# A change to a kernel

A Trainium2 kernel in Tile. Each change is traced through the code before it is run; then its result is given, and at the end why.

## The inputs

From the reference program:

~~~python
D_MODEL = 1024
BATCH = 1
SEQ = 1024
DEPTH = 1
HGRN_EXPAND = 128
HGRN_WIDTH = D_MODEL
HGRN_HEADS = HGRN_WIDTH // HGRN_EXPAND
HGRN_HEAD_V = HGRN_WIDTH // HGRN_HEADS
HGRN_CHUNK = 16
POOL_WINDOWS = (2, 4, 8, 16)
POOL_GROUPS = len(POOL_WINDOWS)
POOL_WIDTH = D_MODEL
POOL_GROUP_DIM = POOL_WIDTH // POOL_GROUPS
D_FF = 4 * D_MODEL
IN_COLS = 4 * HGRN_WIDTH + POOL_WIDTH + 2 * D_MODEL
DEEPNORM_ALPHA = (2.0 * DEPTH) ** 0.25
DEEPNORM_BETA = (8.0 * DEPTH) ** -0.25
LN_EPS = 1e-5
RMS_EPS = 1e-6
kernel_name = "hgrn2_multiscale_pool_gated_hybrid_deepnorm"
_drawn_inputs = setup_inputs
def setup_inputs(seed: int = 0) -> dict:
    key = jax.random.key(seed)
    ks = jax.random.split(key, 15)
    f32 = jnp.float32
    nrm = lambda k, s: jax.random.normal(k, s, f32)
    return {
        "x": nrm(ks[0], (BATCH, SEQ, D_MODEL)),
        "w_in": nrm(ks[1], (DEPTH, D_MODEL, IN_COLS)) * D_MODEL ** -0.5,
        "lb_logits": nrm(ks[2], (DEPTH + 1, HGRN_WIDTH)) * 0.5,
        "hgrn_norm_g": 1.0 + 0.05 * nrm(ks[3], (DEPTH, HGRN_WIDTH)),
        "w_a": nrm(ks[4], (DEPTH, HGRN_WIDTH, D_MODEL)) * HGRN_WIDTH ** -0.5,
        "w_pool": nrm(ks[5], (DEPTH, POOL_GROUPS, POOL_GROUP_DIM, POOL_GROUP_DIM)) * POOL_GROUP_DIM ** -0.5,
        "pool_scale": 1.0 + 0.05 * nrm(ks[6], (DEPTH, POOL_WIDTH)),
        "w_out": nrm(ks[7], (DEPTH, D_MODEL, D_MODEL)) * (D_MODEL ** -0.5) * DEEPNORM_BETA,
        "ln1_g": 1.0 + 0.05 * nrm(ks[8], (DEPTH, D_MODEL)),
        "ln1_b": 0.02 * nrm(ks[9], (DEPTH, D_MODEL)),
        "w_up": nrm(ks[10], (DEPTH, D_MODEL, D_FF)) * D_MODEL ** -0.5,
        "w_down": nrm(ks[11], (DEPTH, D_FF, D_MODEL)) * (D_FF ** -0.5) * DEEPNORM_BETA,
        "ln2_g": 1.0 + 0.05 * nrm(ks[12], (DEPTH, D_MODEL)),
        "ln2_b": 0.02 * nrm(ks[13], (DEPTH, D_MODEL)),
    }
def setup_inputs(seed=0):
    import zlib
    import numpy as np
    out = dict(_drawn_inputs(seed))
    spreads = {}
    factors = {'lb_logits': 6.24, 'hgrn_norm_g': 8.0, 'pool_scale': 4.593, 'ln1_b': 2.727, 'ln2_b': 2.755}
    for name, (base, spread) in spreads.items():
        noise = np.random.default_rng([zlib.crc32(name.encode()), seed]).standard_normal(out[name].shape)
        drawn = base * np.exp(spread * noise) if base else spread * noise
        out[name] = __import__('jax').numpy.asarray(drawn.astype(out[name].dtype))
    for name, factor in factors.items():
        out[name] = (out[name] * factor).astype(out[name].dtype)
    return out
~~~

## The kernel

This version passes the check below. Parts that the changes do not touch are left out, as marked.

~~~python
import math
from contextlib import ExitStack, nullcontext
import concourse.bass as bass
import concourse.tile as tile
from concourse import mybir
from concourse.masks import make_identity
from concourse._compat import with_exitstack
F32 = mybir.dt.float32
F32R = mybir.dt.float32r
U32 = mybir.dt.uint32
AF = mybir.ActivationFunctionType
ALU = mybir.AluOpType
_TC = dict(schedule_with_timeline_sim=True)
P = 128
S = 1024
D = 1024
FF = 4096
KT = D // P
HEADS = 8
HALF = 512
CH = HALF // P
SUB = 16
NB = HALF // SUB
HALO = 16
LINE = 16
WINDOWS = (2, 4, 8, 16)
ALPHA = 2.0 ** 0.25
LN_EPS = 1e-5
RMS_EPS = 1e-6
QSCALE = float(P) ** -0.5
PSUM = bass.MemoryType.PSUM
@with_exitstack
def tile_hybrid_block(
    ctx: ExitStack,
    tc: tile.TileContext,
    x: bass.AP,
# ... lines 37 to 45 left out
    w_up: bass.AP,
    w_down: bass.AP,
    ln2_g: bass.AP,
    ln2_b: bass.AP,
    out: bass.AP,
):
    nc = tc.nc
    V, A, G, PE = nc.vector, nc.scalar, nc.gpsimd, nc.tensor
    x2, out2 = x[0], out[0]
    w_in, w_a, w_out, w_up, w_down, w_pool = (
        t[0] for t in (w_in, w_a, w_out, w_up, w_down, w_pool)
    )
    const = ctx.enter_context(tc.tile_pool(name="const", bufs=1))
    pp = ctx.enter_context(tc.tile_pool(name="pp", bufs=4, space=PSUM))
    hd = ctx.enter_context(tc.tile_pool(name="hd", bufs=1, space=bass.MemoryType.DRAM))
    stat = ctx.enter_context(tc.tile_pool(name="stat", bufs=1))
    pad = ctx.enter_context(tc.tile_pool(name="pad", bufs=1, side="right"))
    G.memset(pad.tile([P, 24], F32, name="pad_top"), 0.0)
    act_scope, rows_scope, w_scope = ExitStack(), ExitStack(), ExitStack()
    act = act_scope.enter_context(tc.tile_pool(name="act", bufs=42))
    rows = rows_scope.enter_context(tc.tile_pool(name="rows", bufs=8, side="right"))
    wp = w_scope.enter_context(tc.tile_pool(name="wp", bufs=3, side="right"))
    seq = [0]
    def nm(s):
        seq[0] += 1
        return f"{s}_{seq[0]}"
    def act_tile():
        return act.tile([P, HALF], F32R, tag="act", name=nm("act"))
    def ps_tile(tag="pj", bufs=4):
        return pp.tile([P, HALF], F32, tag=tag, name=nm("ps_" + tag), bufs=bufs)
    def f(t):
        return t.bitcast(F32)
    def load_weight(src, shape, pool=None, tag="", bufs=3, urgent=True):
        n = shape[0] * shape[1]
        pool = pool or wp
        with tc.high_priority() if urgent else nullcontext():
            raw = wp.tile([P, 1024], F32, tag="raw", name=nm("raw"), bufs=2)
            hi = pool.tile([P, 1024], F32R, tag=tag + "wh", name=nm("wh"), bufs=bufs)
            lo = pool.tile([P, 1024], F32R, tag=tag + "wl", name=nm("wl"), bufs=bufs)
            nc.sync.dma_start(out=raw[:, :n].rearrange("p (a b) -> p a b", b=shape[1]), in_=src)
            A.copy(hi[:, :n], raw[:, :n])
            V.tensor_sub(lo[:, :n], raw[:, :n], f(hi[:, :n]))
        return tuple(t[:, :n].rearrange("p (a b) -> p a b", b=shape[1]) for t in (hi, lo))
    def load_cols(src, c0, kt=KT, ncols=P, **kw):
        return load_weight(src[:, c0 : c0 + ncols].rearrange("(k p) c -> p k c", p=P), (kt, ncols), **kw)
    def load_rows(src, r0, **kw):
        return load_weight(src[r0 : r0 + P, :].rearrange("p (k c) -> p k c", c=HALF), (2, HALF), **kw)
    def mm3(ps, terms):
        n = len(terms)
        for i, (wh, wl, xh, xl) in enumerate(terms):
            PE.matmul(ps, wh, xh, start=i == 0, stop=False)
            PE.matmul(ps, wh, xl, start=False, stop=False)
            PE.matmul(ps, wl, xh, start=False, stop=i == n - 1)
    def split_act(src):
        hi, lo = act_tile(), act_tile()
        A.copy(hi, src)
        V.tensor_sub(lo, src, f(hi))
        return hi, lo
    ident = const.tile([P, P], F32, name="ident")
    make_identity(nc, ident)
    cmask = const.tile([P, P], F32, name="cmask")
# ... lines 107 to 111 left out
    eps_rms = const.tile([P, 1], F32, name="eps_rms")
    G.memset(eps_rms, RMS_EPS)
    eps_ln = const.tile([P, 1], F32, name="eps_ln")
    G.memset(eps_ln, LN_EPS)
    inv_n = const.tile([P, HALO], F32, name="inv_n")
    for i in range(HALO):
        G.memset(inv_n[:, i : i + 1], 1.0 / (i + 1))
    xh = [[None] * KT for _ in range(2)]
    xl = [[None] * KT for _ in range(2)]
    def split_x(u, rt, th, tl, step=CH, banks=False):
        for k in range(KT):
            th[u][k], tl[u][k] = act_tile(), act_tile()
        for c0 in range(0, CH, step):
            w = slice(c0 * P, (c0 + step) * P)
            for k in range(KT):
                ps = ps_tile("hg" if k % 2 and banks else "tr", 2)
                for c in range(c0, c0 + step):
                    PE.transpose(ps[:, c * P : (c + 1) * P], rt[c][:, k * P : (k + 1) * P], ident)
                A.copy(th[u][k][:, w], ps[:, w])
                V.tensor_sub(tl[u][k][:, w], ps[:, w], f(th[u][k][:, w]))
    rt = []
    for t in range(8):
        rt.append(rows.tile([P, D], F32, tag="rows", name=nm("xr")))
        nc.sync.dma_start(out=rt[t], in_=x2[t * P : (t + 1) * P, :])
        if t == 0:
            early = {D: load_cols(w_in, D, urgent=False)}
    split_x(0, rt[:CH], xh, xl, 2, True)
    early[0] = load_cols(w_in, 0, urgent=False)
    split_x(1, rt[CH:], xh, xl, CH, True)
    prm_r = f(act_tile())[0:32, 0:P]
    nc.sync.dma_start(out=prm_r[0:16, :], in_=lb_logits.rearrange("l (j p) -> (l j) p", p=P))
    nc.sync.dma_start(out=prm_r[16:24, :], in_=hgrn_norm_g[0].rearrange("(j p) -> j p", p=P))
    nc.sync.dma_start(out=prm_r[24:32, :], in_=pool_scale[0].rearrange("(j p) -> j p", p=P))
    prm = const.tile([P, 32], F32, name="prm")
    ps = ps_tile("tr", 2)
    PE.transpose(ps[:, 0:32], prm_r, ident[0:32, 0:32])
    V.tensor_copy(prm, ps[:, 0:32])
    g_col, pscale = prm[:, 16:24], prm[:, 24:32]
    lb = const.tile([P, 8], F32, name="lb")
    one_lb = const.tile([P, 8], F32, name="one_lb")
    e01 = const.tile([P, 16], F32, name="e01")
# ... lines 153 to 160 left out
    with tc.tile_pool(name="tmp", bufs=1, side="right") as tmp:
        starts = tmp.tile([P, NB, SUB], F32, name="starts")
        G.memset(starts, 0.0)
        G.memset(starts[:, :, 0:1], 1.0)
        att = [tmp.tile([P, CH, P], F32, name=f"att{i}") for i in range(2)]
        for t in att:
            G.memset(t, 0.0)
        def tt(tag, bufs=1):
            return tmp.tile([P, HALF], F32, tag=tag, name=nm(tag), bufs=bufs)
        def tw(tag, bufs=1):
            width = HALF + (HALO if tag == "sig" else 2 * HALO)
            return tmp.tile([P, width], F32, tag=tag, name=nm(tag), bufs=bufs)[:, : HALO + HALF]
        def small(tag, shape, bufs=2):
            n = math.prod(shape[1:])
            t = tmp.tile([P, max(n, LINE)], F32, tag=tag, name=nm(tag), bufs=bufs)[:, :n]
            return t if len(shape) == 2 else t.rearrange("p (a b) -> p a b", b=shape[2])
        def project(c0, evac):
            wh, wl = early[c0] if c0 in early else load_cols(w_in, c0)
            for u in range(2):
                ps = ps_tile()
                n = HALF // 2 if c0 == D and u == 0 else HALF
                for w in (slice(i, i + n) for i in range(0, HALF, n)):
                    mm3(ps[:, w], [(wh[:, k], wl[:, k], xh[u][k][:, w], xl[u][k][:, w]) for k in range(KT)])
                with tc.high_priority():
                    evac(u, ps)
        def head_inputs(h):
            fs, qs, og = [], [], []
            def ev_f(u, ps):
                t = tw("sig", 4)[:, :HALF]
                A.activation(t, ps, AF.Sigmoid)
                V.tensor_scalar(t, t, one_lb[:, h : h + 1], lb[:, h : h + 1], ALU.mult, ALU.add)
                fs.append(t)
            def ev_q(u, ps):
                t = tt("q", 3)
                A.activation(t, ps, AF.Sigmoid)
                V.scalar_tensor_tensor(t, ps, QSCALE, t, ALU.mult, ALU.mult)
                qs.append(t)
            def ev_og(u, ps):
                t = tt("og", 3)
                A.activation(t, ps, AF.Sigmoid)
                og.append(t)
            project(1 * D + h * P, ev_f)
            project(0 * D + h * P, ev_q)
            project(3 * D + h * P, ev_og)
            return fs, qs, og
        def pair_values(h):
            ws = [
                load_weight(
                    w_in[k4 * P : (k4 + 4) * P, 2 * D + h * P : 2 * D + (h + 2) * P].rearrange("(k p) c -> p k c", p=P),
# ... lines 210 to 214 left out
            for u in range(2):
                v = tmp.tile([P, CH, 2, P], F32, tag="v", name=nm("v"), bufs=3)
# ... lines 217 to 227 left out
        def blk(t):
            return t.rearrange("p (b s) -> p b s", s=SUB)
        def pair(t):
            return t.rearrange("p (b e s) -> p b e s", e=2, s=SUB)
        def half64(t, e):
            return t.rearrange("p (c e b s) -> p c e b s", e=2, b=2, s=2 * SUB)[:, :, e]
        def bc(a, shape):
            return a.unsqueeze(len(a.shape)).to_broadcast(shape)
        def hgrn(h, u, ft, q, v, og, state):
# ... lines 237 to 242 left out
            T = small("T", [P, NB])
# ... lines 244 to 277 left out
            q64 = tmp.tile([P, CH, 2, 32], F32, tag="q64", name=nm("q64"))
            k64 = tmp.tile([P, CH, 2, 32], F32, tag="k64", name=nm("k64"))
# ... lines 280 to 288 left out
            pt = ps_tile("tr", 2)
# ... lines 290 to 293 left out
            ds = ps_tile("hg", 2)
# ... lines 295 to 304 left out
            sc = ps_tile("hg", 2)
# ... lines 306 to 327 left out
            o = ps_tile("hg", 2)
# ... lines 329 to 345 left out
            pt = ps_tile("tr", 2)
# ... lines 347 to 351 left out
        def apply_w_a(hp, parts):
            ws = [load_rows(w_a, (hp + i) * P) for i in range(2)]
            for j in range(8):
                if m[j] is None:
                    m[j] = rows.tile([P, S], F32, tag="rows", name=nm("m"))
# ... lines 357 to 370 left out
        parts = {}
# ... lines 372 to 388 left out
                def ev_pv(u, ps):
                    t = tw("sig", 4)
                    if u == 0:
                        G.memset(t[:, 0:HALO], 0.0)
                    else:
                        G.tensor_copy(t[:, 0:HALO], pv[i][0][:, HALF:])
                    A.copy(t[:, HALO:], ps)
                    pv[i][u] = t
# ... lines 397 to 401 left out
        for g, win in enumerate(WINDOWS):
# ... lines 403 to 405 left out
            for u in range(2):
                for i in range(2):
                    cur = pv[i][u]
                    for lev in range(g + 1):
                        s = 1 << lev
                        nx = tw("tA" if lev % 2 == 0 else "tC")
                        lo = 2 * s - 1
                        V.tensor_add(nx[:, lo:], cur[:, lo:], cur[:, lo - s : HALO + HALF - s])
                        cur = nx
                    pd = tt("tD")
# ... lines 416 to 419 left out
                    hl = tmp.tile([P, 2, HALF], F32R, tag="v", name=nm("pl"), bufs=3)
                    hi, lo = hl[:, 0], hl[:, 1]
                    A.copy(hi, pd)
                    V.tensor_sub(lo, pd, f(hi))
                    pl[u][i] = (hi, lo)
            wph, wpl = load_cols(w_pool[g], 0, kt=2, ncols=256)
            for i in range(2):
                j = 2 * g + i
                gb = [None, None]
                def ev_gb(u, ps):
                    gb[u] = tt("og", 3)
                    A.activation(gb[u], ps, AF.Sigmoid)
                def ev_ga(u, ps):
                    t = tt("tE")
                    A.activation(t, ps, AF.Sigmoid)
                    mu = m[j][:, u * HALF : (u + 1) * HALF]
                    V.tensor_mul(mu, mu, t)
                project(6 * D + j * P, ev_gb)
                project(5 * D + j * P, ev_ga)
                for u in range(2):
                    ps = ps_tile()
                    mm3(ps, [
                        (wph[:, c, i * P : (i + 1) * P], wpl[:, c, i * P : (i + 1) * P], *pl[u][c])
                        for c in range(2)
                    ])
                    V.scalar_tensor_tensor(gb[u], ps, pscale[:, j : j + 1], gb[u], ALU.mult, ALU.mult)
                    mu = m[j][:, u * HALF : (u + 1) * HALF]
                    V.tensor_add(mu, mu, gb[u])
                    merged[u][j] = split_act(mu)
    def stats(t, cc, st):
        V.bn_stats(st[:, cc], t[:, cc * HALF : (cc + 1) * HALF])
    def layer_norm(t, st, gamma, beta, fast=0):
        mv = stat.tile([P, 4], F32, tag="lmv", name=nm("lmv"), bufs=4)
        mean, rstd = mv[:, 0:1], mv[:, 2:3]
        V.bn_aggr(mv[:, 0:2], st)
        A.activation(rstd, mv[:, 1:2], AF.Sqrt, bias=eps_ln)
        if fast:
            parts = [slice(i, i + D // fast) for i in range(0, D, D // fast)]
            for w in parts:
                V.scalar_tensor_tensor(t[:, w], t[:, w], mean, gamma[:, w], ALU.subtract, ALU.mult)
            V.reciprocal(rstd, rstd)
            for w in parts:
                V.scalar_tensor_tensor(t[:, w], t[:, w], rstd, beta[:, w], ALU.mult, ALU.add)
            return
        V.reciprocal(rstd, rstd)
        V.tensor_scalar(mv[:, 3:4], mean, rstd, -1.0, ALU.mult, ALU.mult)
        A.activation(t, t, AF.Identity, bias=mv[:, 3:4], scale=rstd)
        V.tensor_mul(t, t, gamma)
        G.tensor_add(t, t, beta)
    def stat_tile():
        return stat.tile([P, 2, 6], F32, tag="lst", name=nm("lst"), bufs=8)
    def ln_params(pool, **srcs):
        out = []
        for name, src in srcs.items():
            out.append(pool.tile([P, D], F32, tag="ln_" + name, name="ln_" + name))
            nc.scalar.dma_start(out=out[-1], in_=src.to_broadcast([P, D]))
        return out
    NP = FF // P // 2
    hid = [[hd.tile([P, HALF], F32, tag=f"h{i}_{s}", name=f"h{i}_{s}") for s in range(7)] for i in range(NP)]
    xd = [hd.tile([P, D], F32, tag=f"x{t}", name=f"x{t}") for t in range(8)]
    r = [None] * 8
    xc = {name: [None] * CH for name in ("a11", "a12", "a22", "s1", "s2", "s3", "s4")}
    xf = {name: [None] * CH for name in ("a11", "a12")}
    def split(src, tile_of):
        hi, lo = tile_of(), tile_of()
        A.copy(hi, src)
        V.tensor_sub(lo, src, f(hi))
        return hi, lo
    def transposed(u, k):
        ps = ps_tile("tr", 2)
        for c in range(CH):
            PE.transpose(ps[:, c * P : (c + 1) * P], r[u * CH + c][:, k * P : (k + 1) * P], ident)
        return ps
    def first_tokens():
        for k in range(KT):
            name, kp = ("a11", "a12")[k // CH], k % CH
            ps = transposed(0, k)
            xc[name][kp] = split(ps, act_tile)
            xf[name][kp] = f(act_tile())
            A.copy(xf[name][kp], ps)
    def second_tokens():
        s1 = []
        for kp in range(CH):
            ps = transposed(1, kp)
            a21 = f(act_tile())
            A.copy(a21, ps)
            ps = transposed(1, kp + CH)
            xc["a22"][kp] = split(ps, xx_tile)
            s1.append(f(act_tile()))
            V.tensor_add(s1[kp], a21, ps)
            V.tensor_sub(a21, xf["a11"][kp], a21)
            xc["s3"][kp] = split(a21, xx_tile)
            s2 = xf["a11"][kp]
            V.tensor_sub(s2, s1[kp], s2)
            xc["s2"][kp] = split(s2, act_tile)
            V.tensor_sub(xf["a12"][kp], xf["a12"][kp], s2)
        for kp in range(CH):
            xc["s1"][kp] = split(s1[kp], act_tile)
        for kp in range(CH):
            xc["s4"][kp] = split(xf["a12"][kp], act_tile)
    xx = act_scope.enter_context(tc.tile_pool(name="xx", bufs=1, reuse_waits="tile"))
    n_x = [0]
    def xx_tile():
        n_x[0] += 1
        return act_tile() if n_x[0] > 15 else xx.tile([P, HALF], F32R, tag="x", name=nm("x"), bufs=15)
    with tc.tile_pool(name="wo", bufs=1, side="right", reuse_waits="tile") as mp:
        moving = dict(pool=mp, tag="m", bufs=2)
        st1 = [None] * 8
        for cc in range(2):
            wo = []
            for k2 in range(0, KT, 2):
                hi, lo = load_weight(
                    w_out[k2 * P : (k2 + 2) * P, cc * HALF : (cc + 1) * HALF].rearrange("(k p) c -> p k c", p=P),
                    (2, HALF), **({} if (cc * 8 + k2) // 2 in (0, 1, 2, 5, 6, 7) else moving),
                )
                for k in range(2):
                    wo.append((hi[:, k], lo[:, k]))
            if cc == 0:
                g1, b1 = ln_params(mp, g1=ln1_g, b1=ln1_b)
            for t in range(8):
                u, c = divmod(t, CH)
                if cc == 0:
                    r[t] = rows.tile([P, D], F32, tag="rows", name=nm("r"))
                    st1[t] = stat_tile()
                    nc.sync.dma_start(out=r[t], in_=x2[t * P : (t + 1) * P, :])
                ps = ps_tile()
                w = slice(c * P, (c + 1) * P)
                mm3(ps, [(merged[u][k][0][:, w], merged[u][k][1][:, w], *wo[k]) for k in range(KT)])
                rc = r[t][:, cc * HALF : (cc + 1) * HALF]
                V.scalar_tensor_tensor(rc, rc, ALPHA, ps, ALU.mult, ALU.add)
                stats(r[t], cc, st1[t])
                if cc == 1:
                    layer_norm(r[t], st1[t], g1, b1, 2 if c >= CH - 2 else 0)
                    nc.sync.dma_start(out=xd[t], in_=r[t])
                    if t == CH - 1:
                        first_tokens()
        second_tokens()
    w_scope.close()
    rows_scope.close()
    first_w = ctx.enter_context(tc.tile_pool(name="fw", bufs=1, side="right", reuse_waits="tile"))
    def down_rows(pool, b, g):
        raw = pool.tile([P, 4, D], F32, tag="draw", name=nm("draw"), bufs=2)
        r0 = (b * M + g * 2) * 2 * P
        for k in range(0, 4, 2):
            nc.sync.dma_start(
                out=raw[:, k : k + 2], in_=w_down[r0 + k * P : r0 + (k + 2) * P, :].rearrange("(k p) c -> p k c", p=P)
            )
        v = raw.rearrange("p (g s) (n c) -> p g s n c", s=2, n=2)
        return [v[:, :, s, n] for s in range(2) for n in range(2)]
    M = 4
    with tc.tile_pool(name="up", bufs=1, side="right", reuse_waits="tile") as up:
        def c_tile():
            return up.tile([P, HALF], F32, tag="c", name=nm("c"), bufs=8)
        def w_raw(i):
            raw = []
            for kh in range(2):
                t = up.tile([P, CH, 2, P], F32, tag="raw", name=nm("raw"), bufs=2)
                nc.sync.dma_start(
                    out=t.rearrange("p k n c -> p k (n c)"),
                    in_=w_up[kh * HALF : (kh + 1) * HALF, i * 2 * P : (i + 1) * 2 * P].rearrange("(k p) c -> p k c", p=P),
                )
                raw += [t[:, :, 0], t[:, :, 1]]
            return raw
        def w_part(src):
            return split(src, lambda: up.tile([P, CH, P], F32R, tag="w", name=nm("w"), bufs=14))
        def w_diff(a, b):
            t = up.tile([P, CH, P], F32, tag="t", name=nm("t"), bufs=3)
            V.tensor_sub(t, a, b)
            return t
        def prod(ps, w, name, first):
            wh, wl = w
            for k, (th, tl) in enumerate(xc[name]):
                PE.matmul(ps, wh[:, k], th, start=first and k == 0, stop=False, skip_group_check=True)
                PE.matmul(ps, wh[:, k], tl, start=False, stop=False, skip_group_check=True)
                PE.matmul(ps, wl[:, k], th, start=False, stop=k == CH - 1, skip_group_check=True)
        def copied(ps):
            t = c_tile()
            A.copy(t, ps)
            return t
        def added(a, ps):
            V.tensor_add(a, a, ps)
            return a
        def relu2(t, src):
            A.activation(t, src, AF.Relu)
            A.activation(t, t, AF.Square)
            return t
        for i in range(NP):
            b11, b12, b21, b22 = w_raw(i)
            pa, pc, pz = ps_tile(), ps_tile(), ps_tile("hg", 2)
            with tc.high_priority() if i < 2 else nullcontext():
                w1, w2 = w_part(b11), w_part(b21)
            prod(pa, w1, "a11", True)
            c11 = copied(pa)
            prod(pc, w2, "a12", True)
            if i == NP - 2:
                ws0 = [down_rows(first_w, 0, g) for g in range(2)]
            t1 = w_diff(b12, b11)
            t2 = w_diff(b22, t1)
            prod(pa, w_part(t2), "s2", False)
            h11 = relu2(added(c11, pc), c11)
            c21 = copied(pa)
            prod(pz, w_part(w_diff(b22, b12)), "s3", True)
            c22 = copied(pz)
            prod(pa, w_part(t1), "s1", False)
            V.tensor_sub(t2, b21, t2)
            prod(pz, w_part(t2), "a22", False)
            h22 = relu2(added(c22, pa), c22)
            prod(pa, w_part(b22), "s4", False)
            h21 = relu2(added(c21, pz), c21)
            h12 = relu2(c_tile(), pa)
            def put(slot, t):
                nc.sync.dma_start(out=hid[i][slot], in_=t)
            s1 = c_tile()
            V.tensor_add(s1, h21, h22)
            put(4, s1)
            put(3, h22)
            V.tensor_sub(h21, h11, h21)
            put(5, h21)
            put(0, h11)
            s2 = c_tile()
            V.tensor_sub(s2, s1, h11)
            put(2, s2)
            s4 = c_tile()
            V.tensor_sub(s4, h12, s2)
            put(1, h12)
            put(6, s4)
    act_scope.close()
    with (
        tc.tile_pool(name="dn", bufs=1, reuse_waits="tile") as dn,
        tc.tile_pool(name="dr", bufs=1, side="right", reuse_waits="tile") as dr,
    ):
        def d_tile(tag, bufs, dt=F32):
            return (dn if tag == "dt" else dr).tile([P, 2, HALF], dt, tag=tag, name=nm(tag), bufs=bufs)
        def d_split(src, tag):
            return split(src, lambda: d_tile(tag, 8, F32R))
        def d_diff(a, b):
            t = d_tile("dt", 5)
            V.tensor_sub(t, a, b)
            return t
        touched = set()
        def add_to(t, n, ps):
            y = r[t][:, n * HALF : (n + 1) * HALF]
            if (t, n) not in touched:
                V.scalar_tensor_tensor(y, y, ALPHA, ps, ALU.mult, ALU.add)
                touched.add((t, n))
            else:
                V.tensor_add(y, y, ps)
        steps = (
            ("p1", 0, 1, True, (0, 0)), ("p6", 2, 1, False, (1, 0)), ("p7", 5, 0, True, (1, 1)),
            ("p4", 3, 0, False, (1, 0)), ("p5", 4, 1, False, (1, 1)), ("p2", 1, 0, True, (0, 0)),
            ("p3", 6, 1, False, (0, 1)),
        )
        NBLK = NP // M
        for b in range(NBLK):
            banks = [
                [ps_tile() for _ in range(CH)],
                [ps_tile(tag, 2) for tag in ("hg", "hg", "tr", "tr")],
            ]
            if b % 2:
                banks.reverse()
            ws = [down_rows(dn if b % 2 else first_w, b, g) for g in range(2)] if b else ws0
            if b == 0:
                for t in range(8):
                    r[t] = dn.tile([P, D], F32, tag="y", name=nm("y"), bufs=8)
                    nc.gpsimd.dma_start(out=r[t], in_=xd[t])
            t1, t2 = [None] * 2, [None] * 2
            for name, slot, chain, fresh, (u, nh) in steps:
                ops = []
                for g in range(2):
                    hf = d_tile("hf", 3)
                    for p in range(2):
                        nc.sync.dma_start(out=hf[:, p], in_=hid[b * M + g * 2 + p][slot])
                    hp = d_split(hf, "dh")
                    b11, b12, b21, b22 = ws[g]
                    if name == "p6":
                        t1[g] = d_diff(b12, b11)
                        t2[g] = d_diff(b22, t1[g])
                    elif name == "p4":
                        V.tensor_sub(t2[g], b21, t2[g])
                    src = dict(p1=b11, p2=b21, p6=t2[g], p5=t1[g], p4=t2[g], p3=b22).get(name)
                    if name == "p7":
                        src = d_diff(b22, b12)
                    ops.append((*hp, *d_split(src, "dw")))
                last = b == NBLK - 1
                if last and name == "p1":
                    g2, b2 = ln_params(dn, g2=ln2_g, b2=ln2_b)
                for c in range(CH):
                    ps = banks[1 - chain][c]
                    w = slice(c * P, (c + 1) * P)
                    for n in range(M):
                        hh, hl, wh, wl = (t[:, n % 2] for t in ops[n // 2])
                        PE.matmul(ps, hh[:, w], wh, start=fresh and n == 0, stop=False, skip_group_check=True)
                        PE.matmul(ps, hh[:, w], wl, start=False, stop=False, skip_group_check=True)
                        PE.matmul(ps, hl[:, w], wh, start=False, stop=n == M - 1, skip_group_check=True)
                    t = u * CH + c
                    add_to(t, nh, ps)
                    if last and name in ("p5", "p3"):
                        st = stat_tile()
                        for cc in range(2):
                            stats(r[t], cc, st)
                        layer_norm(r[t], st, g2, b2, 2 if t == CH - 1 else 1)
                        for q, eng in enumerate((nc.sync, nc.scalar) if t == CH - 1 else (nc.sync,)):
                            w = slice(q * HALF, (q + 1) * HALF if t == CH - 1 else D)
                            eng.dma_start(out=out2[t * P : (t + 1) * P, w], in_=r[t][:, w])
_INS = [
    "x", "w_in", "lb_logits", "hgrn_norm_g", "w_a", "w_pool", "pool_scale", "w_out",
    "ln1_g", "ln1_b", "w_up", "w_down", "ln2_g", "ln2_b",
]
_OUTS = [((1, 1024, 1024), "float32")]
def kernel(**inputs):
    import numpy as _np
    import concourse.bacc as _bacc
    import concourse.tile as _tile
    from concourse import mybir as _mybir
    from concourse.bass_utils import run_bass_kernel_spmd as _run
    nc = _bacc.Bacc("TRN2", target_bir_lowering=False, num_devices=1)
    arrays, args = {}, []
    for name in _INS:
        a = _np.ascontiguousarray(inputs[name])
        arrays[f"in_{name}_dram"] = a
        args.append(nc.dram_tensor(f"in_{name}_dram", a.shape, _mybir.dt.from_np(a.dtype), kind="ExternalInput").ap())
    for i, (shape, dtype) in enumerate(_OUTS):
        dt = _mybir.dt.from_np(_np.dtype(dtype))
        args.append(nc.dram_tensor(f"out_{i}_dram", shape, dt, kind="ExternalOutput").ap())
    with _tile.TileContext(nc, **_TC) as tc:
        tile_hybrid_block(tc, *args)
    r = _run(nc, [arrays], core_ids=[0])
# ... lines 747 to 749 left out
~~~

## The check

Each version is built for the chip and then run in the instruction-level simulator with its race detector on. The run must end, and the outputs must be finite and agree with the reference within bounds. A version can fail by a data race, a semaphore race, a deadlock, NaN or inf, wrong values, a read of memory that it has not written, or a refusal by the build. The simulator fills memory that was never written with NaN and refuses most reads of bytes that still belong to an earlier tile. Tile gives a tile its slot at its first write; tiles of one tag take their slots in the order in which the code first writes them, while other ready work may be reordered; a deadlock over slots is found when the kernel is built.

## Change 1, to the kernel above

~~~diff
--- before.py
+++ after.py
@@ -61,8 +61,8 @@
     stat = ctx.enter_context(tc.tile_pool(name="stat", bufs=1))
     pad = ctx.enter_context(tc.tile_pool(name="pad", bufs=1, side="right"))
     G.memset(pad.tile([P, 24], F32, name="pad_top"), 0.0)
-    act_scope, rows_scope, w_scope = ExitStack(), ExitStack(), ExitStack()
-    act = act_scope.enter_context(tc.tile_pool(name="act", bufs=42))
+    rows_scope, w_scope = ExitStack(), ExitStack()
+    act = ctx.enter_context(tc.tile_pool(name="act", bufs=21))
     rows = rows_scope.enter_context(tc.tile_pool(name="rows", bufs=8, side="right"))
     wp = w_scope.enter_context(tc.tile_pool(name="wp", bufs=3, side="right"))
     seq = [0]
@@ -70,7 +70,7 @@
         seq[0] += 1
         return f"{s}_{seq[0]}"
     def act_tile():
-        return act.tile([P, HALF], F32R, tag="act", name=nm("act"))
+        return act.tile([P, 2, HALF], F32R, tag="act", name=nm("act"))
     def ps_tile(tag="pj", bufs=4):
         return pp.tile([P, HALF], F32, tag=tag, name=nm("ps_" + tag), bufs=bufs)
     def f(t):
@@ -97,7 +97,8 @@
             PE.matmul(ps, wh, xl, start=False, stop=False)
             PE.matmul(ps, wl, xh, start=False, stop=i == n - 1)
     def split_act(src):
-        hi, lo = act_tile(), act_tile()
+        t = act_tile()
+        hi, lo = t[:, 0], t[:, 1]
         A.copy(hi, src)
         V.tensor_sub(lo, src, f(hi))
         return hi, lo
@@ -120,7 +121,8 @@
     xl = [[None] * KT for _ in range(2)]
     def split_x(u, rt, th, tl, step=CH, banks=False):
         for k in range(KT):
-            th[u][k], tl[u][k] = act_tile(), act_tile()
+            t = act_tile()
+            th[u][k], tl[u][k] = t[:, 0], t[:, 1]
         for c0 in range(0, CH, step):
             w = slice(c0 * P, (c0 + step) * P)
             for k in range(KT):
@@ -138,7 +140,7 @@
     split_x(0, rt[:CH], xh, xl, 2, True)
     early[0] = load_cols(w_in, 0, urgent=False)
     split_x(1, rt[CH:], xh, xl, CH, True)
-    prm_r = f(act_tile())[0:32, 0:P]
+    prm_r = f(act_tile())[0:32, 0, 0:P]
     nc.sync.dma_start(out=prm_r[0:16, :], in_=lb_logits.rearrange("l (j p) -> (l j) p", p=P))
     nc.sync.dma_start(out=prm_r[16:24, :], in_=hgrn_norm_g[0].rearrange("(j p) -> j p", p=P))
     nc.sync.dma_start(out=prm_r[24:32, :], in_=pool_scale[0].rearrange("(j p) -> j p", p=P))
@@ -478,50 +480,47 @@
     hid = [[hd.tile([P, HALF], F32, tag=f"h{i}_{s}", name=f"h{i}_{s}") for s in range(7)] for i in range(NP)]
     xd = [hd.tile([P, D], F32, tag=f"x{t}", name=f"x{t}") for t in range(8)]
     r = [None] * 8
-    xc = {name: [None] * CH for name in ("a11", "a12", "a22", "s1", "s2", "s3", "s4")}
-    xf = {name: [None] * CH for name in ("a11", "a12")}
+    xx = ctx.enter_context(tc.tile_pool(name="xx", bufs=8))
+    xp = {name: [None] * CH for name in ("a11", "a12", "a22", "s1", "s2", "s3", "s4")}
+    def xx_tile():
+        return xx.tile([P, 2, HALF], F32R, tag="x", name=nm("x"))
     def split(src, tile_of):
         hi, lo = tile_of(), tile_of()
         A.copy(hi, src)
         V.tensor_sub(lo, src, f(hi))
         return hi, lo
+    def split_into(t, src):
+        A.copy(t[:, 0], src)
+        V.tensor_sub(t[:, 1], src, f(t[:, 0]))
     def transposed(u, k):
         ps = ps_tile("tr", 2)
         for c in range(CH):
             PE.transpose(ps[:, c * P : (c + 1) * P], r[u * CH + c][:, k * P : (k + 1) * P], ident)
         return ps
     def first_tokens():
-        for k in range(KT):
-            name, kp = ("a11", "a12")[k // CH], k % CH
-            ps = transposed(0, k)
-            xc[name][kp] = split(ps, act_tile)
-            xf[name][kp] = f(act_tile())
-            A.copy(xf[name][kp], ps)
+        for kp in range(CH):
+            xp["s4"][kp] = act_tile()
+            for i, name in enumerate(("a11", "a12")):
+                ps = transposed(0, i * CH + kp)
+                xp[name][kp] = xx_tile()
+                A.copy(f(xp["s4"][kp])[:, i], ps)
+                split_into(xp[name][kp], ps)
     def second_tokens():
-        s1 = []
+        s1, s2, s3, s4 = (xp[name] for name in ("s1", "s2", "s3", "s4"))
         for kp in range(CH):
-            ps = transposed(1, kp)
-            a21 = f(act_tile())
-            A.copy(a21, ps)
+            s3[kp], s1[kp], s2[kp], xp["a22"][kp] = (act_tile() for _ in range(4))
+            a11, a12, a21 = f(s4[kp])[:, 0], f(s4[kp])[:, 1], f(s3[kp])[:, 1]
+            A.copy(a21, transposed(1, kp))
             ps = transposed(1, kp + CH)
-            xc["a22"][kp] = split(ps, xx_tile)
-            s1.append(f(act_tile()))
-            V.tensor_add(s1[kp], a21, ps)
-            V.tensor_sub(a21, xf["a11"][kp], a21)
-            xc["s3"][kp] = split(a21, xx_tile)
-            s2 = xf["a11"][kp]
-            V.tensor_sub(s2, s1[kp], s2)
-            xc["s2"][kp] = split(s2, act_tile)
-            V.tensor_sub(xf["a12"][kp], xf["a12"][kp], s2)
-        for kp in range(CH):
-            xc["s1"][kp] = split(s1[kp], act_tile)
-        for kp in range(CH):
-            xc["s4"][kp] = split(xf["a12"][kp], act_tile)
-    xx = act_scope.enter_context(tc.tile_pool(name="xx", bufs=1, reuse_waits="tile"))
-    n_x = [0]
-    def xx_tile():
-        n_x[0] += 1
-        return act_tile() if n_x[0] > 15 else xx.tile([P, HALF], F32R, tag="x", name=nm("x"), bufs=15)
+            V.tensor_add(f(s1[kp])[:, 1], a21, ps)
+            split_into(xp["a22"][kp], ps)
+            V.tensor_sub(f(s2[kp])[:, 1], f(s1[kp])[:, 1], a11)
+            V.tensor_sub(a21, a11, a21)
+            V.tensor_sub(a12, a12, f(s2[kp])[:, 1])
+            split_into(s2[kp], f(s2[kp])[:, 1])
+        for t in (s3, s1, s4):
+            for kp in range(CH):
+                split_into(t[kp], f(t[kp])[:, 1])
     with tc.tile_pool(name="wo", bufs=1, side="right", reuse_waits="tile") as mp:
         moving = dict(pool=mp, tag="m", bufs=2)
         st1 = [None] * 8
@@ -556,17 +555,17 @@
         second_tokens()
     w_scope.close()
     rows_scope.close()
-    first_w = ctx.enter_context(tc.tile_pool(name="fw", bufs=1, side="right", reuse_waits="tile"))
-    def down_rows(pool, b, g):
-        raw = pool.tile([P, 4, D], F32, tag="draw", name=nm("draw"), bufs=2)
-        r0 = (b * M + g * 2) * 2 * P
-        for k in range(0, 4, 2):
-            nc.sync.dma_start(
-                out=raw[:, k : k + 2], in_=w_down[r0 + k * P : r0 + (k + 2) * P, :].rearrange("(k p) c -> p k c", p=P)
-            )
-        v = raw.rearrange("p (g s) (n c) -> p g s n c", s=2, n=2)
-        return [v[:, :, s, n] for s in range(2) for n in range(2)]
+    fw = ctx.enter_context(tc.tile_pool(name="fw", bufs=1, reuse_waits="tile"))
     M = 4
+    def down_rows(pool, b):
+        out = []
+        rows_of = w_down[b * M * 2 * P : (b + 1) * M * 2 * P, :].rearrange("(n s p) c -> s p n c", s=2, p=P)
+        for s in range(2):
+            t = pool.tile([P, M, D], F32, tag="draw", name=nm("draw"), bufs=2)
+            for n in range(0, M, 2):
+                nc.sync.dma_start(out=t[:, n : n + 2], in_=rows_of[s][:, n : n + 2])
+            out.append(t)
+        return out
     with tc.tile_pool(name="up", bufs=1, side="right", reuse_waits="tile") as up:
         def c_tile():
             return up.tile([P, HALF], F32, tag="c", name=nm("c"), bufs=8)
@@ -588,7 +587,8 @@
             return t
         def prod(ps, w, name, first):
             wh, wl = w
-            for k, (th, tl) in enumerate(xc[name]):
+            for k in range(CH):
+                th, tl = xp[name][k][:, 0], xp[name][k][:, 1]
                 PE.matmul(ps, wh[:, k], th, start=first and k == 0, stop=False, skip_group_check=True)
                 PE.matmul(ps, wh[:, k], tl, start=False, stop=False, skip_group_check=True)
                 PE.matmul(ps, wl[:, k], th, start=False, stop=k == CH - 1, skip_group_check=True)
@@ -612,7 +612,7 @@
             c11 = copied(pa)
             prod(pc, w2, "a12", True)
             if i == NP - 2:
-                ws0 = [down_rows(first_w, 0, g) for g in range(2)]
+                ws0 = down_rows(fw, 0)
             t1 = w_diff(b12, b11)
             t2 = w_diff(b22, t1)
             prod(pa, w_part(t2), "s2", False)
@@ -643,19 +643,15 @@
             V.tensor_sub(s4, h12, s2)
             put(1, h12)
             put(6, s4)
-    act_scope.close()
-    with (
-        tc.tile_pool(name="dn", bufs=1, reuse_waits="tile") as dn,
-        tc.tile_pool(name="dr", bufs=1, side="right", reuse_waits="tile") as dr,
-    ):
-        def d_tile(tag, bufs, dt=F32):
-            return (dn if tag == "dt" else dr).tile([P, 2, HALF], dt, tag=tag, name=nm(tag), bufs=bufs)
-        def d_split(src, tag):
-            return split(src, lambda: d_tile(tag, 8, F32R))
-        def d_diff(a, b):
-            t = d_tile("dt", 5)
-            V.tensor_sub(t, a, b)
-            return t
+        def ring(n, tile_of):
+            ts = [tile_of() for _ in range(n)]
+            i = [0]
+            def take():
+                i[0] += 1
+                return ts[(i[0] - 1) % n]
+            return take
+        dh, dw = ring(8, act_tile), ring(8, act_tile)
+        dt = ring(5, act_tile)
         touched = set()
         def add_to(t, n, ps):
             y = r[t][:, n * HALF : (n + 1) * HALF]
@@ -664,63 +660,83 @@
                 touched.add((t, n))
             else:
                 V.tensor_add(y, y, ps)
+        def quarters(ws, g):
+            return [ws[s][:, g * 2 : g * 2 + 2, n * HALF : (n + 1) * HALF] for s in range(2) for n in range(2)]
+        def diff(a, b):
+            t = f(dt())
+            V.tensor_sub(t, a, b)
+            return t
         steps = (
             ("p1", 0, 1, True, (0, 0)), ("p6", 2, 1, False, (1, 0)), ("p7", 5, 0, True, (1, 1)),
-            ("p4", 3, 0, False, (1, 0)), ("p5", 4, 1, False, (1, 1)), ("p2", 1, 0, True, (0, 0)),
-            ("p3", 6, 1, False, (0, 1)),
+            ("p4", 3, 0, False, (1, 0)), ("p5", 4, 1, False, (1, 1)), ("p3", 6, 1, False, (0, 1)),
+            ("p2", 1, 0, True, (0, 0)),
         )
         NBLK = NP // M
-        for b in range(NBLK):
-            banks = [
-                [ps_tile() for _ in range(CH)],
-                [ps_tile(tag, 2) for tag in ("hg", "hg", "tr", "tr")],
-            ]
-            if b % 2:
-                banks.reverse()
-            ws = [down_rows(dn if b % 2 else first_w, b, g) for g in range(2)] if b else ws0
-            if b == 0:
-                for t in range(8):
-                    r[t] = dn.tile([P, D], F32, tag="y", name=nm("y"), bufs=8)
-                    nc.gpsimd.dma_start(out=r[t], in_=xd[t])
-            t1, t2 = [None] * 2, [None] * 2
-            for name, slot, chain, fresh, (u, nh) in steps:
-                ops = []
-                for g in range(2):
-                    hf = d_tile("hf", 3)
-                    for p in range(2):
-                        nc.sync.dma_start(out=hf[:, p], in_=hid[b * M + g * 2 + p][slot])
-                    hp = d_split(hf, "dh")
-                    b11, b12, b21, b22 = ws[g]
-                    if name == "p6":
-                        t1[g] = d_diff(b12, b11)
-                        t2[g] = d_diff(b22, t1[g])
-                    elif name == "p4":
-                        V.tensor_sub(t2[g], b21, t2[g])
-                    src = dict(p1=b11, p2=b21, p6=t2[g], p5=t1[g], p4=t2[g], p3=b22).get(name)
-                    if name == "p7":
-                        src = d_diff(b22, b12)
-                    ops.append((*hp, *d_split(src, "dw")))
-                last = b == NBLK - 1
-                if last and name == "p1":
-                    g2, b2 = ln_params(dn, g2=ln2_g, b2=ln2_b)
-                for c in range(CH):
-                    ps = banks[1 - chain][c]
-                    w = slice(c * P, (c + 1) * P)
-                    for n in range(M):
-                        hh, hl, wh, wl = (t[:, n % 2] for t in ops[n // 2])
-                        PE.matmul(ps, hh[:, w], wh, start=fresh and n == 0, stop=False, skip_group_check=True)
-                        PE.matmul(ps, hh[:, w], wl, start=False, stop=False, skip_group_check=True)
-                        PE.matmul(ps, hl[:, w], wh, start=False, stop=n == M - 1, skip_group_check=True)
-                    t = u * CH + c
-                    add_to(t, nh, ps)
-                    if last and name in ("p5", "p3"):
-                        st = stat_tile()
-                        for cc in range(2):
-                            stats(r[t], cc, st)
-                        layer_norm(r[t], st, g2, b2, 2 if t == CH - 1 else 1)
-                        for q, eng in enumerate((nc.sync, nc.scalar) if t == CH - 1 else (nc.sync,)):
-                            w = slice(q * HALF, (q + 1) * HALF if t == CH - 1 else D)
-                            eng.dma_start(out=out2[t * P : (t + 1) * P, w], in_=r[t][:, w])
+        banks = [[ps_tile() for _ in range(CH)], [ps_tile(tag, 2) for tag in ("hg", "hg", "tr", "tr")]]
+        ws = ws0
+        t1, t2 = [None] * 2, [None] * 2
+        def step(b, name, slot, chain, fresh, u, nh, hf_tile):
+            ops = []
+            for g in range(2):
+                hf = hf_tile()
+                for p in range(2):
+                    nc.sync.dma_start(out=hf[:, p], in_=hid[b * M + g * 2 + p][slot])
+                b11, b12, b21, b22 = quarters(ws, g)
+                if name == "p6":
+                    t1[g] = diff(b12, b11)
+                    t2[g] = diff(b22, t1[g])
+                elif name == "p4":
+                    V.tensor_sub(t2[g], b21, t2[g])
+                src = dict(p1=b11, p2=b21, p6=t2[g], p5=t1[g], p4=t2[g], p3=b22).get(name)
+                if name == "p7":
+                    src = diff(b22, b12)
+                ops.append((*split(hf, dh), *split(src, dw)))
+            for c in range(CH):
+                ps = banks[1 - chain][c]
+                w = slice(c * P, (c + 1) * P)
+                for n in range(M):
+                    hh, hl, wh, wl = (t[:, n % 2] for t in ops[n // 2])
+                    PE.matmul(ps, hh[:, w], wh, start=fresh and n == 0, stop=False, skip_group_check=True)
+                    PE.matmul(ps, hh[:, w], wl, start=False, stop=False, skip_group_check=True)
+                    PE.matmul(ps, hl[:, w], wh, start=False, stop=n == M - 1, skip_group_check=True)
+                yield c, ps
+        def load_y(u):
+            for t in range(u * CH, u * CH + CH):
+                r[t] = f(xx_tile()).rearrange("p a b -> p (a b)")
+                nc.gpsimd.dma_start(out=r[t], in_=xd[t])
+        name, slot, chain, fresh, (u, nh) = steps[0]
+        done = list(step(0, name, slot, chain, fresh, u, nh, lambda: up.tile([P, 2, HALF], F32, tag="raw", name=nm("hf"), bufs=2)))
+        load_y(0)
+        for c, ps in done:
+            add_to(c, nh, ps)
+        load_y(1)
+    dr = ctx.enter_context(tc.tile_pool(name="dr", bufs=1, side="right", reuse_waits="tile"))
+    for b in range(NBLK):
+        if b:
+            ws = ws_nxt
+        last = b == NBLK - 1
+        for i, (name, slot, chain, fresh, (u, nh)) in enumerate(steps):
+            if b == 0 and i == 0:
+                continue
+            if i == 2 and not last:
+                ws_nxt = down_rows(fw if b % 2 else dr, b + 1)
+            if i == 2 and last:
+                g2, b2 = ln_params(dr, g2=ln2_g, b2=ln2_b)
+            for c, ps in step(b, name, slot, chain, fresh, u, nh, lambda: dr.tile([P, 2, HALF], F32, tag="hf", name=nm("hf"), bufs=3)):
+                t = u * CH + c
+                add_to(t, nh, ps)
+                if last and name == "p3":
+                    st1[t] = stat_tile()
+                    stats(r[t], 1, st1[t])
+                if last and name in ("p5", "p2"):
+                    if name == "p5":
+                        st1[t] = stat_tile()
+                        stats(r[t], 1, st1[t])
+                    stats(r[t], 0, st1[t])
+                    layer_norm(r[t], st1[t], g2, b2, 2 if t == CH - 1 else 1)
+                    for q, eng in enumerate((nc.sync, nc.scalar) if t == CH - 1 else (nc.sync,)):
+                        w = slice(q * HALF, (q + 1) * HALF if t == CH - 1 else D)
+                        eng.dma_start(out=out2[t * P : (t + 1) * P, w], in_=r[t][:, w])
 _INS = [
     "x", "w_in", "lb_logits", "hgrn_norm_g", "w_a", "w_pool", "pool_scale", "w_out",
     "ln1_g", "ln1_b", "w_up", "w_down", "ln2_g", "ln2_b",
~~~

### Trace

1. Hunks in order.
- Pools: `act` goes from 42 slots of 2 KiB to 21 of `[P, 2, HALF]`, 4 KiB, and lives in `ctx`.
- `split_act`, `split_x`, `prm_r`: hi/lo become halves 0 and 1 of one tile.
- `xx`: 8 slots of 4 KiB. `xp` replaces `xc`/`xf`; `first_tokens` and `second_tokens` are rewritten with in-place splits.
- `fw` moves left; `down_rows` loads by s, two `[P, M, D]` tiles per block.
- `prod` reads `xp`; `ws0 = down_rows(fw, 0)`.
- Down phase: rings `dh` 8, `dw` 8, `dt` 5 over `act` tiles; p3 goes before p2; banks are taken once; block 0's p1 runs inside `up`; y sits in `xx`; later weights alternate between `dr` and `fw`.

2. Act slots, first half. `split_x` takes 16, `prm_r` a 17th that dies after its transpose. The merged pairs number 16, so at most 5 fit while x lives. Does the sixth pair deadlock? `merged[u][j] = split_act(mu)` only reads `m[j]`; the later `project` calls do not read merged. The splits can wait until the last projection frees x. The old ring had the same 10 half-slots spare. Closed.

3. Token tiles. `first_tokens` takes 4 act (`xp["s4"]`) and 8 `xx` (a11, a12). `second_tokens` takes 4 per kp, 16 in all. That is 20 of 21 once merged is read, and the merged matmuls precede `second_tokens` in code and need none of them. Closed.

4. In-place values. For kp=0: s4 holds a11 in half 0 and a12 in half 1; s3 half 1 holds a21. s1 half 1 = a21+a22. s2 half 1 = s1−a11. Then a21 becomes a11−a21, and a12 becomes a12−s2. Does a split destroy a source early? `split_into(s2[kp], ...)` copies half 1 into half 0, then subtracts elementwise at identical addresses. s4's half 0 (a11) is overwritten only in the final loop, after all a11 reads. Each half is written before it is read. These match the old s1..s4.

5. Weights. The row in the new tile is `b*M*2*P + n*2P + s*P + p`; the old one was `(b*M+g*2)*2*P + (2n'+s)*P + p`. With n = 2g+n' they are equal. `quarters` yields (s,n) = 00, 01, 10, 11, that is b11, b12, b21, b22. The loaders use `fw` (b=0), `dr` (b=1), `fw` (b=2), `dr` (b=3), two slots each. Block 2's load waits only for block 0's reads. Closed.

6. Space in `up`. Left: act 86016, xx 32768, fw 32768 = 151552 bytes. Right: c 16384, raw 8192, w 28672, t 6144 = 59392. Sum 210944; against about 208 KiB that leaves about 1,900. Printed const payloads: 512+512+4+4+64+128+32+32+64 = 1352. Stat: lmv 64, lst 384 = 448. Pad 96. Together 1896, so about nothing remains before rounding. With each small tile rounded to 32 bytes the three come to 1408+640+96 = 2144, which is about 250 over. The Trainium skill's SBUF page gives only an approximate usable figure of 208 KiB, and the rounding is not settled here, so a refusal remains possible but is not shown. The down phase needs left 148 KiB plus `dr` 32+12+8 KiB = 200 KiB, clear of this.

7. Rings and slots. 8+8+5 = 21 ring tiles equal the 21 slots. First writes come after the up products in code, and those products need no ring tile, so the 20 token tiles drain. y takes the 8 `xx` slots after the last a11/a12 products. The ring tiles are never replaced, so no further slot is asked for.

8. Ring `dh`/`dw` reuse. Each g takes 2 of each and a step takes 4 of each, so a tile recurs two steps later. The earlier step's matmuls read it first in program order, and Tile tracks the write against those reads. The contents are dead by then. Closed.

9. Ring `dt`. `take` returns `ts[(i[0] - 1) % n]` with n=5. Does any result have to survive more than four further takes? Block 0:
- p6, g=0: `t1[g] = diff(b12, b11)` gives ts[0]; `t2[g]` gives ts[1].
- p6, g=1: t1[1] is ts[2], t2[1] is ts[3].
- p7, g=0: `src = diff(b22, b12)` gives ts[4].
- p7, g=1: sixth take, index 5 % 5 = 0, gives ts[0].

So p7's second difference is written into the tile that `t1[0]` names. Is t1[0] still needed? Yes: `p5=t1[g]` is read two steps later, and nothing rewrites it in between; p4 changes only `t2[g]`.

10. Was the old code the same? It also had five buffers and six tiles. There, however, p7 g=0's difference had no reader after its split, so its slot was released for the sixth tile while t1[0] kept its own. The fixed modulo order removes that choice. No race arises: the write is ordered after p6's reads of t1[0] and before p5's read. The data is simply wrong.

11. Later blocks. Block 1 starts at count 6: t1[0]=ts[1], t2[0]=ts[2], t1[1]=ts[3], t2[1]=ts[4], p7 takes ts[0], then ts[1], which is t1[0] again. Blocks 2 and 3 shift by one more each: t1[0] is ts[2], then ts[3], and each is overwritten by the block's sixth take. Every block is hit.

12. Effect. In p5 the g=0 half multiplies s1 of two hidden tiles by (b22−b12) of the g=1 rows instead of b12−b11 of its own. Two of four inner tiles are wrong in every block. p5 feeds `(1, 1)`, tokens 512 to 1023, columns 512 to 1023. p3 continues the same chain-1 bank with `fresh` False, so the error also enters `(0, 1)`. The replaced matrix is unrelated and of comparable size, so the error is far above rounding and remains finite.

13. Remaining places. Chain 1 is p1, p6, p5, p3; chain 0 is p7, p4, then p2 with `fresh` True. Swapping p3 and p2 keeps both chains. p1 restarts `banks[0]` in each next block after p3's `add_to` reads. LayerNorm for tokens 0..3 has cc=1 stats at p3 and cc=0 at p2; for 4..7 both at p5. Each half is complete by then. hf as `up` tag `raw` is 4 KiB, equal to that slot.

14. Weighing. The `dt` overwrite is certain on every schedule and meets a finite but incorrect result. The only thing that could come earlier is a refusal over the last bytes of SBUF in `up`, which the printed sums leave open. The forecast is wrong values, through `t1[0]`.

Verdict before the run: it gives wrong values (chance of passing: 3 in 100).

### Result

The version was refused by the build.

~~~text
ValueError: Not enough space for pool "up" with 58 kb per partition, max_allocated=0 in MemoryType.SB. There was 57.75 kb per partition left
  Pool allocated at kernel.py:569
  line 761, in kernel: tile_hybrid_block(tc, *args)
~~~

## Trying a fix

The message says that pool `up` wants 58 kb and finds 57.75 kb. Its printed tags, c 16384, raw 8192, w 28672 and t 6144, make 59392 bytes, which is 58 kb; the shortfall is 256 bytes. `act` and `fw` keep their old totals, but `xx` grows from 15 x 2048 to 8 x 4096 bytes, so `xx = ctx.enter_context(...)` with `bufs=8` adds 2048. Step 6 left this open. Its eight tiles hold all of y, so the cut belongs in `up`. Tag `t` must keep 3, because the third difference comes before `w_part(t1)`. One slot fewer of `w` frees 2048 bytes, and its users release in code order. The overwrite of `t1[0]` in steps 9 to 11 also needs mending: the two p7 differences need a tile of their own.

~~~diff
--- before.py
+++ after.py
@@ -581,5 +581,5 @@
             return raw
         def w_part(src):
-            return split(src, lambda: up.tile([P, CH, P], F32R, tag="w", name=nm("w"), bufs=14))
+            return split(src, lambda: up.tile([P, CH, P], F32R, tag="w", name=nm("w"), bufs=13))
         def w_diff(a, b):
             t = up.tile([P, CH, P], F32, tag="t", name=nm("t"), bufs=3)
@@ -652,5 +652,5 @@
             return take
         dh, dw = ring(8, act_tile), ring(8, act_tile)
-        dt = ring(5, act_tile)
+        dt, dz = ring(4, act_tile), ring(1, act_tile)
         touched = set()
         def add_to(t, n, ps):
@@ -663,6 +663,6 @@
         def quarters(ws, g):
             return [ws[s][:, g * 2 : g * 2 + 2, n * HALF : (n + 1) * HALF] for s in range(2) for n in range(2)]
-        def diff(a, b):
-            t = f(dt())
+        def diff(a, b, take=dt):
+            t = f(take())
             V.tensor_sub(t, a, b)
             return t
@@ -690,5 +690,5 @@
                 src = dict(p1=b11, p2=b21, p6=t2[g], p5=t1[g], p4=t2[g], p3=b22).get(name)
                 if name == "p7":
-                    src = diff(b22, b12)
+                    src = diff(b22, b12, dz)
                 ops.append((*split(hf, dh), *split(src, dw)))
             for c in range(CH):
~~~

`up` now needs 57344 bytes, 56 kb, under the 57.75 kb left. With 13 `w` slots, a later part waits for earlier products, and none of those needs a later part, so no deadlock should follow. The rings still total 21 tiles. Four `dt` takes per block give t1 and t2 fixed tiles, and p7's second write follows the first split's reads. A fault in the rewritten phases that the refusal hid remains the main risk, but a small one. Chance of passing: 87 in 100.

The patched version was refused by the build.

~~~text
DOES NOT COMPILE: [INTERNAL_ERROR] [NCC_INLA001] Unhandled exception with message: === BIR verification failed ===
Reason: Instruction output is consumed by FP32r matmult I-7783 but is not rounded to FP32r
Instruction: I-7627
Opcode: TensorTensor
Instruction Source: (TensorTensor: I-7627)Source Kernel "kernel:"File "kernel.py",line 517
Output index: 0
Argument AP:
Access Pattern: [[1024,128],[1,512]]
Offset: 512
Memory Location: {act_1133_7611}@SB<0,39040>(128x4096)#Internal DebugInfo: <act_1133_7611||[128, 2, 512]>
[cut]
~~~

### A second try, on top of the first

The space refusal is gone, and the build names a fault it hid. Offset 512 and step 1 over 512 elements are half 1 of a `[P, 2, HALF]` `act` tile. Line 517, counted from the hunk header, is `V.tensor_sub(f(s2[kp])[:, 1], ...)`, a plain F32 write. A matmul of "s2" takes that half as FP32r. `split_into` does overwrite it with an F32R result first, yet the refusal still names the earlier writer, so it likely goes by the named tile. The in-place splits of the change set this off, for s1, s3 and s4 as well. The values must stay F32 for the lo parts, so rounding them is no cure. They need tiles that no matmul reads. One tile for a11 and a12 and one for a21 and s1 fit if each kp is split before the next. The message is cut.

~~~diff
--- before.py
+++ after.py
@@ -483,4 +483,5 @@
     xx = ctx.enter_context(tc.tile_pool(name="xx", bufs=8))
     xp = {name: [None] * CH for name in ("a11", "a12", "a22", "s1", "s2", "s3", "s4")}
+    xf = [None] * CH
     def xx_tile():
         return xx.tile([P, 2, HALF], F32R, tag="x", name=nm("x"))
@@ -500,26 +501,25 @@
     def first_tokens():
         for kp in range(CH):
-            xp["s4"][kp] = act_tile()
+            xf[kp] = f(act_tile())
             for i, name in enumerate(("a11", "a12")):
                 ps = transposed(0, i * CH + kp)
                 xp[name][kp] = xx_tile()
-                A.copy(f(xp["s4"][kp])[:, i], ps)
+                A.copy(xf[kp][:, i], ps)
                 split_into(xp[name][kp], ps)
     def second_tokens():
-        s1, s2, s3, s4 = (xp[name] for name in ("s1", "s2", "s3", "s4"))
         for kp in range(CH):
-            s3[kp], s1[kp], s2[kp], xp["a22"][kp] = (act_tile() for _ in range(4))
-            a11, a12, a21 = f(s4[kp])[:, 0], f(s4[kp])[:, 1], f(s3[kp])[:, 1]
+            y = f(act_tile())
+            a11, a12, a21, s1 = xf[kp][:, 0], xf[kp][:, 1], y[:, 0], y[:, 1]
             A.copy(a21, transposed(1, kp))
             ps = transposed(1, kp + CH)
-            V.tensor_add(f(s1[kp])[:, 1], a21, ps)
+            V.tensor_add(s1, a21, ps)
+            xp["a22"][kp] = act_tile()
             split_into(xp["a22"][kp], ps)
-            V.tensor_sub(f(s2[kp])[:, 1], f(s1[kp])[:, 1], a11)
             V.tensor_sub(a21, a11, a21)
-            V.tensor_sub(a12, a12, f(s2[kp])[:, 1])
-            split_into(s2[kp], f(s2[kp])[:, 1])
-        for t in (s3, s1, s4):
-            for kp in range(CH):
-                split_into(t[kp], f(t[kp])[:, 1])
+            V.tensor_sub(a11, s1, a11)
+            V.tensor_sub(a12, a12, a11)
+            for name, src in (("s3", a21), ("s1", s1), ("s2", a11), ("s4", a12)):
+                xp[name][kp] = act_tile()
+                split_into(xp[name][kp], src)
     with tc.tile_pool(name="wo", bufs=1, side="right", reuse_waits="tile") as mp:
         moving = dict(pool=mp, tag="m", bufs=2)
~~~

Tiles read by FP32r matmuls now receive only F32R writes, and the arithmetic keeps its values. The new risk is the slot count. In the last kp, 15 finished pairs, the a11/a12 tile, the a21/s1 tile and four new pairs make 21; s4 then takes the a21/s1 slot, whose last reader, the s1 split, precedes it. So 21 slots just suffice. Pool sizes are unchanged. A further hidden fault in the down phase remains possible. Chance of passing: 83 in 100.

The patched version passed the check.

The pass confirms that the space and the rounding refusals are gone; the patched version was not run on a chip. The patch cures both for the check. It gives up one `w` slot, the in-place splits of the token tiles and the later splitting of s3, s1 and s4. The `dz` hunk closes the overwrite of `t1[0]` by the code, but no run tested it alone. No other place to mend shows.

## Why change 1 failed

The rule, from the first message, is that a pool must fit whole beside the pools still open. The smaller `xx` left the earlier kernel 1792 bytes to spare around the same `up` lines. From the second: the build refuses an unrounded F32 `TensorTensor` write to bytes of a tile that an FP32r matmul later reads from that tile, even if a rounded write to those bytes comes in between. The message names half 1 of an s2 tile; whether an F32 write to other bytes of such a tile would also be refused is not shown. Before, the F32 values of a11, a12, a21 and s1 sat in `f(act_tile())` tiles of their own.

On a chip. The build refuses this version, so no program exists and nothing reaches a chip.

The trace in hindsight. Step 6 formed the right sum and left it undecided: "a refusal remains possible but is not shown". Its rounded figure already stood about 250 bytes over. The 32-byte rounding it called unsettled is the allocator's stated padding of SBUF tiles, and the Trainium skill's page on SBUF supports the roughly 208 KiB limit. Against about 212,800 bytes the message implies about 2,100 bytes in the small pools, where step 6 had 2144, and the sign was already right. Comparing with the passing kernel would have shown the lost margin.

Step 14 called the space refusal "the only thing that could come earlier" than the wrong values. The second refusal also came earlier. Step 4 checked the values of the in-place splits and not the dtype of each write to a tile that a matmul reads.

The overwrite of `t1[0]` in steps 9 to 12 holds by the code, and its effect was not run. The patched version lacks it, since each block takes its four lasting differences from a ring of four and both p7 differences from `dz`.

To carry over. When slots are merged or regrouped in a nearly full SBUF, add every open pool with its 32-byte padding, compare with the passing kernel's margin, and let an overrun decide ahead of any wrong-value fault. When F32 values move into a tile that an FP32r matmul reads, check the dtype of every write to the bytes that the matmul reads, those overwritten later included.
